# A change to a kernel

A Trainium2 kernel in Tile for eight cores. Each change is traced through the code before it is run; then its result is given, and at the end why.

## The inputs

From the reference program:

~~~python
D_MODEL = 1024
BATCH = 1
SEQ = 1024
DEPTH = 1
D_MIX = D_MODEL
HY_WIDTH = D_MIX // 4
LRU_WIDTH = D_MIX // 4
MLA_HEADS = 8
MLA_V_DIM = (D_MIX - HY_WIDTH - LRU_WIDTH) // MLA_HEADS
MLA_NOPE_DIM = MLA_V_DIM
MLA_ROPE_DIM = MLA_V_DIM // 2
MLA_KV_LORA = 4 * MLA_V_DIM
MLA_Q_LORA = 12 * MLA_V_DIM
ROPE_THETA = 10000.0
Q_BLOCK = 128
HY_ORDER = 2
HY_SHORT_CONV = 3
HY_POS_EMB = 33
HY_FILTER_FFN = 64
HY_FAST_DECAY = 0.3
HY_SLOW_DECAY = 1.5
HY_DECAY_TARGET = 1e-2
LRU_BLOCKS = 4
LRU_BLOCK_WIDTH = LRU_WIDTH // LRU_BLOCKS
LRU_CONV = 4
LRU_C = 8.0
N_EXPERTS = 16
EC_CAPACITY_FACTOR = 2
EXPERT_FF = D_MODEL
EPS = 1e-5
IN_SIZES = [(HY_ORDER + 1) * HY_WIDTH, LRU_WIDTH, LRU_WIDTH, MLA_Q_LORA, MLA_KV_LORA, MLA_ROPE_DIM]
N_IN = sum(IN_SIZES)
IN_SPLITS = [int(v) for v in np.cumsum(IN_SIZES)[:-1]]
kernel_name = "hybrid_hyena_rglru_mla_ecmoe_encoder"
F32 = jnp.float32
~~~

The reference program's inputs, by name, type and shape, before any split over the cores:

~~~text
x: bfloat16 [1, 1024, 1024]
ln_in_g: bfloat16 [1024]
ln_in_b: bfloat16 [1024]
w_in: bfloat16 [1, 1024, 2336]
hy_conv_w: bfloat16 [1, 3, 768]
hy_conv_b: bfloat16 [1, 768]
hy_ffn_w1: bfloat16 [1, 33, 64]
hy_ffn_b1: bfloat16 [1, 64]
hy_sin_f1: bfloat16 [1, 64]
hy_ffn_w2: bfloat16 [1, 64, 64]
hy_ffn_b2: bfloat16 [1, 64]
hy_sin_f2: bfloat16 [1, 64]
hy_ffn_w3: bfloat16 [1, 64, 1024]
hy_skip: bfloat16 [1, 2, 256]
lru_conv_w: bfloat16 [1, 4, 256]
lru_conv_b: bfloat16 [1, 256]
lru_wa: bfloat16 [1, 2, 4, 64, 64]
lru_ba: bfloat16 [1, 2, 256]
lru_wx: bfloat16 [1, 2, 4, 64, 64]
lru_bx: bfloat16 [1, 2, 256]
lru_lambda: bfloat16 [1, 2, 256]
mla_q_norm_g: bfloat16 [1, 768]
mla_w_uq: bfloat16 [1, 768, 768]
mla_kv_norm_g: bfloat16 [1, 256]
mla_w_ukv: bfloat16 [1, 256, 1024]
group_norm_g: bfloat16 [1, 1024]
w_out: bfloat16 [1, 1024, 1024]
ln_mix_g: bfloat16 [1, 1024]
ln_mix_b: bfloat16 [1, 1024]
router_w: bfloat16 [1, 1024, 16]
exp_w_gate: bfloat16 [1, 16, 1024, 1024]
exp_w_up: bfloat16 [1, 16, 1024, 1024]
exp_w_down: bfloat16 [1, 16, 1024, 1024]
ln_ffn_g: bfloat16 [1, 1024]
ln_ffn_b: bfloat16 [1, 1024]
~~~

## The kernel

This version passes the check below. Parts that the changes do not touch are left out, as marked.

~~~python
import numpy as np
import ml_dtypes
from concourse import bass, mybir
NC8 = ("core_a", "core_b", "hbm")
PAIR = ("core_a", "core_b")
GRP = [list(range(8))]
DT = mybir.dt
BF, FH, F32, I32 = DT.bfloat16, DT.float16, DT.float32, DT.int32
OP = mybir.AluOpType
ACT = mybir.ActivationFunctionType
ALPHA = 2.0 ** 0.25
EPS = 1e-5
def input_shard_spec():
    return {
        "x": (None, NC8, None),
        "exp_w_gate": (None, NC8, None, None),
        "exp_w_up": (None, NC8, None, None),
        "exp_w_down": (None, NC8, None, None),
        "hy_skip": (None, None, NC8),
        "lru_ba": (None, None, NC8),
        "lru_bx": (None, None, NC8),
        "lru_lambda": (None, None, NC8),
# ... lines 23 to 27 left out
def _tables():
# ... lines 29 to 31 left out
    th = np.pi / 1024 * np.outer(n + 0.5, n + 0.5)
# ... lines 33 to 61 left out
    freqs = np.linspace(1e-4, 15, 16, dtype=f4)[None, :]
    ang = (2.0 * np.pi * ti * freqs / 1024).astype(f4)
    z = np.concatenate([t, np.cos(ang), -np.sin(ang)], axis=-1).astype(f4)
    zh = z.astype(bf)
# ... lines 66 to 75 left out
    pc = np.zeros((8, 128, 320), f4)
    pb = np.zeros((8, 64, 96), f4)
    for c in range(8):
        w_ = win[:, 32 * c:32 * c + 32]
        w_ = np.concatenate([w_[idx], w_[1023 - idx]], axis=0)
        pc[c, :, 0:256] = w_.reshape(8, 128, 32).transpose(1, 0, 2).reshape(128, 256)
        tk = slice(128 * c, 128 * c + 128)
        pc[c, :, 256:288] = np.concatenate([co[tk], co[tk]], -1)
        pc[c, :, 288:320] = np.concatenate([-si[tk], si[tk]], -1)
        o = 32 * (c % 2)
        pb[c, :, 0:64] = np.eye(64)
        pb[c, o:o + 32, 64:96] = np.eye(32)
    return qt, fc, bc.astype(hf), zs, pc, pb.astype(hf)
def kernel(tc, ins, outs, dbg=None):
    nc = tc.nc
    V, S, G, T, D = nc.vector, nc.scalar, nc.gpsimd, nc.tensor, nc.sync
# ... lines 92 to 94 left out
    def dump(name, ap):
        if dbg is not None:
            dbg(name, ap)
    def after(inst, dep, sync=True):
        tc.add_manual_dep(inst.ins, dep.ins.name, mybir.DependencyInfo(
            mybir.DependencyClass.Sync if sync else mybir.DependencyClass.NoSync, mybir.DependencyReason.DATA),
            reason="pace")
        return inst
# ... lines 103 to 105 left out
    blk = nc.s_assert_within(pid // 2, 0, 3)
    def mm(out, lhsT, rhs, start=True, stop=True):
        return T.matmul(out, lhsT=lhsT, rhs=rhs, start=start, stop=stop)
    cp = tc.sbuf_pool(name="const", bufs=1)
    cp_ = cp.__enter__()
    wp = tc.sbuf_pool(name="expw", bufs=1)
    wp_ = wp.__enter__()
    def ct(shape, dt, name, pool=None):
        return (pool or cp_).tile(shape, dt, name=name)
# ... lines 115 to 117 left out
    def big():
        cnt[0] += 1
        return pp.tile([128, 1024], F32, name="big%d" % cnt[0], tag="big", bufs=2)
    def sml():
        cnt[0] += 1
        return pp.tile([128, 512], F32, name="sml%d" % cnt[0], tag="sml", bufs=4)
    fc = ct([128, 512], F32, "fc")
    bc = ct([128, 144], FH, "bc")
    pc = ct([128, 320], F32, "pc")
    idf, iota, um = fc[:, 0:128], fc[:, 128:256], fc[:, 256:384]
    cst, ebase = fc[:, 416:448].rearrange("p (k g) -> p k g", g=8), fc[:, 402:410]
    idb, mskq, mskg = bc[:, 0:128], bc[:, 128:130], bc[:, 130:133]
    epsT = ct([128, 8], F32, "epsT")
    V.memset(epsT[:], -0.5)
    ones_b = ct([128, 1], FH, "ones_b")
    V.memset(ones_b[:], 1.0)
    x1 = ct([128, 1024], F32, "x1")
    Wg = [ct([128, 8, 1024], BF, "Wg%d" % e, wp_) for e in range(2)]
    al_cm = tc.sbuf_pool(name="al", bufs=1, side="right", reuse_waits="tile")
    al = al_cm.__enter__()
    pl_cm = tc.sbuf_pool(name="pl", bufs=1, side="right", reuse_waits="tile")
    pl = pl_cm.__enter__()
    pa_cm = tc.sbuf_pool(name="pa", bufs=1, side="right", reuse_waits="tile")
    pa = pa_cm.__enter__()
    P_ = lambda shape, dt, name, tag=None: pl.tile(shape, dt, name=name, **(dict(tag=tag) if tag else {}))
    A = lambda shape, dt, name, tag=None: pa.tile(shape, dt, name=name, **(dict(tag=tag) if tag else {}))
    L = lambda shape, dt, name, tag=None: al.tile(shape, dt, name=name, **(dict(tag=tag) if tag else {}))
    def s4(shape, dt, name):
        return pa.tile(shape, dt, name=name, tag="s4", bufs=2)
    def s2(shape, dt, name):
        return pa.tile(shape, dt, name=name, tag="s2", bufs=5)
    xt = A([128, 1024], BF, "xt")
    D.dma_start(out=xt[:], in_=ins["x"][0])
    vt = A([48, 128], BF, "vt")
    V.memset(vt[:], 0.0)
    S.dma_start(out=bc[:], in_=bc_d[:, :])
    S.dma_start(out=vt[0:8, :], in_=ins["ln_in_g"][:].rearrange("(a p) -> a p", p=128))
    S.dma_start(out=vt[8:16, :], in_=ins["ln_in_b"][:].rearrange("(a p) -> a p", p=128))
    lmb = A([128, 1], BF, "lmb")
    for h in range(2):
        G.dma_start(out=lmb[64 * h:64 * h + 64, :], in_=ins["lru_lambda"][0].rearrange("d (c o) -> (d c) o", o=1))
    zs = s4([33, 2, 1024], BF, "zs")
    D.dma_start(out=zs[:], in_=zs_d[:, :, :])
    w1t = A([33, 64], BF, "w1t")
    D.dma_start(out=w1t[:], in_=ins["hy_ffn_w1"][0])
    vf = A([4, 128], BF, "vf")
    for i, k in enumerate(["hy_ffn_b1", "hy_sin_f1", "hy_ffn_b2", "hy_sin_f2"]):
        G.dma_start(out=vf[i:i + 1, :].rearrange("o (a b) -> o a b", a=2),
                    in_=ins[k][0:1, None, :].broadcast_to([1, 2, 64]))
    w2b = A([64, 64], BF, "w2b")
    D.dma_start(out=w2b[:], in_=ins["hy_ffn_w2"][0])
    wsel = A([128, 8, 352], BF, "wsel")
    wiv = ins["w_in"][0].rearrange("(c p) n -> p c n", p=128)
    D.dma_start(out=wsel[:, :, 192:320], in_=wiv[:, :, bass.ds(pid * 128 + 1280, 128)])
    w3t = A([64, 4, 32], BF, "w3t")
    w3v = ins["hy_ffn_w3"][0].rearrange("j (g n) -> j g n", n=256)
    D.dma_start(out=w3t[:], in_=w3v[:, :, bass.ds(pid * 32, 32)])
    D.dma_start(out=pc[:], in_=pc_d[bass.ds(pid, 1)].rearrange("o p f -> (o p) f"))
    D.dma_start(out=wsel[:, :, 96:160], in_=wiv[:, :, bass.ds(blk * 64 + 768, 64)])
    D.dma_start(out=wsel[:, :, 160:192], in_=wiv[:, :, bass.ds(pid * 32 + 1024, 32)])
    D.dma_start(out=fc[:], in_=fc_d[:, :])
    D.dma_start(out=wsel[:, :, 320:352], in_=wiv[:, :, 2304:2336])
    for g in range(3):
        D.dma_start(out=wsel[:, :, 32 * g:32 * g + 32], in_=wiv[:, :, bass.ds(pid * 32 + 256 * g, 32)])
    qt = P_([128, 2, 4, 512], FH, "qt")
    ORD = [[slice(None), slice(None, None, -1)], [slice(None, None, -1), slice(None)]]
# ... lines 184 to 186 left out
    def stats(src, name, pool):
        st = pool.tile([128, 2, 6], F32, name=name + "st")
        for h in range(2):
            V.bn_stats(out=st[:, h, :], in_=src[:, 512 * h:512 * h + 512])
        mv = pool.tile([128, 2], F32, name=name + "mv")
        V.bn_aggr(out=mv[:], in_=st[:])
        rs = pool.tile([128, 1], F32, name=name + "rs")
        V.tensor_scalar_add(rs[:], mv[:, 1:2], EPS)
        G.tensor_tensor(out=rs[:], in0=rs[:], in1=epsT[:, 0:1], op=OP.pow)
        return mv, rs
    def columns(src, n, name):
        ps = sml()
        mm(ps[:, 0:n], src[0:n, :], idb[0:n, 0:n])
        out = ct([128, n], F32, name)
        V.tensor_copy(out[:], ps[:, 0:n])
        return out
    sp = A([128, 8], F32, "sp")
# ... lines 204 to 206 left out
    V.tensor_scalar(out=sp[:, 0:1], in0=lam, scalar1=-1.0, scalar2=0.0, op0=OP.mult, op1=OP.max)
    V.tensor_scalar_mul(sp[:, 1:2], lam, -1.0)
    V.tensor_tensor(out=sp[:, 1:2], in0=sp[:, 1:2], in1=lam, op=OP.min)
    G.tensor_tensor(out=sp[:, 1:2], in0=sp[:, 7:8], in1=sp[:, 1:2], op=OP.pow)
    S.activation(out=sp[:, 1:2], in_=sp[:, 1:2], func=ACT.Ln, bias=1.0)
    V.tensor_tensor(out=sp[:, 0:1], in0=sp[:, 0:1], in1=sp[:, 1:2], op=OP.add)
    V.tensor_scalar_mul(sp[:, 2:3], sp[:, 0:1], 4.0)
    V.tensor_scalar_mul(sp[:, 3:4], sp[:, 0:1], -4.0)
    S.activation(out=sp[:, 1:2], in_=sp[:, 7:8], func=ACT.Sin)
    mv, rs = stats(xt, "l0", pa)
    vc = columns(vt, 16, "vc")
    xn = A([128, 1024], FH, "xn")
# ... lines 219 to 231 left out
    def bcast(out, src, pat, gates=()):
        kw = dict(repeat=pat) if " S " not in pat.split("->")[0] else dict(rearrange=pat)
        with tc.collective(replica_groups=GRP, shared_outs=[out], sems=1) as cc:
            inc = cc.remote_dma_broadcast_einops(out, src, remote_sem=cc.sems[0], **kw)
            trig = [i for i in nc.cur_bb.bb.instructions if "RemoteDMABroadcast" in type(i).__name__ or "RemoteDMABroadcast" in str(i)[:120]][-1]
            for g in gates:
                m_ = G.memset(g, 0.0)
                tc.add_manual_dep(m_.ins, trig.name, mybir.DependencyInfo(
                    mybir.DependencyClass.NoSync, mybir.DependencyReason.DATA), reason="after the send")
            cc.wait_inc(cc.sems[0], inc, acquire=[out])
# ... lines 242 to 244 left out
    D.dma_start(out=wuq, in_=ins["mla_w_uq"][0].rearrange("(r p) n -> p r n", p=128))
    D.dma_start(out=wuk, in_=ins["mla_w_ukv"][0].rearrange("(r p) n -> p r n", p=128))
    vu = A([48, 128], BF, "vu")
    G.memset(vu[:], 0.0)
    G.dma_start(out=vu[8:14, :], in_=ins["mla_q_norm_g"][0].rearrange("(r a) -> r a", a=128))
    G.dma_start(out=vu[14:16, :], in_=ins["mla_kv_norm_g"][0].rearrange("(r a) -> r a", a=128))
    for i, k in enumerate(["lru_ba", "lru_bx"]):
        G.dma_start(out=vu[16 + i:17 + i, :].rearrange("o (h d c) -> o h d c", h=2, d=2),
                    in_=ins[k][:, None, :, :].broadcast_to([1, 2, 2, 32]))
    hw = ins["hy_conv_w"][0].rearrange("j (g n) -> j g n", n=256)
    D.dma_start(out=vu[0:3, 0:96].rearrange("j (g n) -> j g n", g=3), in_=hw[:, :, bass.ds(pid * 32, 32)])
    G.dma_start(out=vu[3:7, 0:64], in_=ins["lru_conv_w"][0])
    G.dma_start(out=vu[7:8, 0:64], in_=ins["lru_conv_b"][0:1, :])
    Dj = [P_([97, 96], BF, "Dj%d" % j) for j in range(3)]
    D.dma_start(out=Dj[1][96:97, :].rearrange("o (g n) -> o g n", g=3),
                in_=ins["hy_conv_b"][0:1].rearrange("o (g n) -> o g n", n=256)[:, :, bass.ds(pid * 32, 32)])
    pbt = A([64, 96], FH, "pbt")
    D.dma_start(out=pbt[:], in_=pb_d[bass.ds(pid, 1)].rearrange("o p f -> (o p) f"))
    wgt = A([64, 128], BF, "wgt")
    for i, k in enumerate(["lru_wa", "lru_wx"]):
        D.dma_start(out=wgt[:, 64 * i:64 * i + 64].rearrange("p (a b) -> p a b", a=2),
                    in_=ins[k][0, :, 0].rearrange("d j k -> j d k")[:, :, bass.ds(par * 32, 32)])
    skb = P_([128, 64], BF, "skb")
    G.dma_start(out=skb[:], in_=ins["hy_skip"][0].rearrange("o c -> (o c)")[None, :].broadcast_to([128, 64]))
# ... lines 269 to 272 left out
    G.dma_start(out=gsb[0:1, :, 0:32], in_=gn[0:1, 0:256].rearrange("o (r a) -> o r a", a=32))
    G.dma_start(out=gsb[1:2, :, 32:64], in_=gn[0:1, 256:512].rearrange("o (r a) -> o r a", a=32))
    G.dma_start(out=gsb[2:3, :, 64:128], in_=gn[0:1, 512:1024].rearrange("o (r a) -> o r a", a=64))
# ... lines 276 to 278 left out
    TWO_PI = float(2 * np.pi)
    MAGIC = float(1.5 * 2 ** 23)
    vfc = columns(vf, 4, "vfc")
    def sin_layer(ps, bcol, fcol, name, h):
        fs = pa.tile([128, 2], F32, name=name + "fs")
        V.tensor_scalar_mul(fs[:, 0:1], vfc[:, fcol:fcol + 1], 1.0 / TWO_PI)
        V.tensor_tensor(out=fs[:, 1:2], in0=fs[:, 0:1], in1=vfc[:, bcol:bcol + 1], op=OP.mult)
        uk = s4([128, 2, 512], F32, name + "uk")
        u, k = uk[:, 0, :], uk[:, 1, :]
        V.tensor_scalar(out=u, in0=ps, scalar1=fs[:, 0:1], scalar2=fs[:, 1:2], op0=OP.mult, op1=OP.add)
        V.tensor_scalar(out=k, in0=u, scalar1=MAGIC, scalar2=MAGIC, op0=OP.add, op1=OP.subtract)
        V.tensor_tensor(out=u, in0=u, in1=k, op=OP.subtract)
        S.activation(out=h[:], in_=u, func=ACT.Sin, scale=TWO_PI * (1 - 1e-6))
        return h
# ... lines 293 to 313 left out
    FR = P_([128, 2, 4, 128], F32, "FR")
    FG = P_([128, 4, 2, 128], FH, "FG")
    for h in range(2):
        ps = sml()
# ... lines 318 to 322 left out
        wv = pc[:, 128 * h:128 * h + 128].rearrange("p (t c) -> p t c", c=32)
        V.tensor_tensor(out=FR[:, h].rearrange("p t (g c) -> p t g c", c=32),
                        in0=ps[:].rearrange("p (t g c) -> p t g c", t=4, c=32),
                        in1=wv[:, :, None, :].broadcast_to([128, 4, 4, 32]), op=OP.mult)
    G.tensor_tensor(out=FG[:, :, 0, :], in0=FR[:, 0], in1=FR[:, 1], op=OP.add)
    G.tensor_tensor(out=FG[:, 0:2, 1, :], in0=FR[:, 0, 0:2], in1=FR[:, 1, 0:2], op=OP.subtract)
    G.tensor_tensor(out=FG[:, 2:4, 1, :], in0=FR[:, 1, 2:4], in1=FR[:, 0, 2:4], op=OP.subtract)
# ... lines 330 to 332 left out
    V.tensor_tensor(out=hb0s[:], in0=hb0[:, 0:64], in1=skb[:], op=OP.subtract)
    V.tensor_scalar_mul(hb0s[:], hb0s[:], -1.0 / 32)
    vcu = columns(vu, 19, "vcu")
# ... lines 336 to 341 left out
    def project(c0, n, h):
        ps = sml()
        for c in range(8):
            mm(ps[0:n, :].rearrange("p (r t) -> p r t", r=4), wsel[:, c, c0:c0 + n],
               xTa[:, 4 * h:4 * h + 4, c, :], c == 0, c == 7)
        return ps
    cqT = A([128, 1024], FH, "cqT")
    for h in range(2):
        ps = project(192, 128, h)
# ... lines 351 to 353 left out
    D.dma_start(out=qt[:].rearrange("p a b c -> p (a b c)"), in_=qt_d[:, :])
# ... lines 355 to 360 left out
    xg = A([32, 1024], FH, "xg")
    for h in range(2):
        ps = project(96, 96, h)
# ... lines 364 to 369 left out
    def project_hy(p_, o_, h):
        ps = project(0, 96, h)
        e_ = 511 * (1 - h)
        S.copy(p_[0:96, 1:513], (ps[0:96, ::-1] if h else ps[0:96, :]))
        S.copy(o_[0:96, 513:514], ps[0:96, e_:e_ + 1])
# ... lines 375 to 379 left out
    V.tensor_tensor(out=kr[:, 1, :], in0=kr[:, 0, :], in1=cc_, op=OP.mult)
    V.tensor_tensor(out=kr[:, 2, :].rearrange("p (a b) -> p a b", a=2),
                    in0=kr[:, 0, :].rearrange("p (a b) -> p a b", a=2)[:, ::-1, :],
                    in1=ss_.rearrange("p (a b) -> p a b", a=2), op=OP.mult)
    V.tensor_tensor(out=pay[:, :, 160:192], in0=kr[:, 1:2, :].broadcast_to([128, 8, 32]),
                    in1=kr[:, 2:3, :].broadcast_to([128, 8, 32]), op=OP.add)
# ... lines 386 to 389 left out
    S.activation(out=csq[:], in_=cqR[:], func=ACT.Square)
# ... lines 391 to 395 left out
    V.tensor_tensor(out=rr[:], in0=prs[:, 0:2], in1=fc[:, 400:402], op=OP.add)
# ... lines 397 to 408 left out
    qa = A([128, 2, 8, 32], FH, "qa")
    S.activation(out=qs[:], in_=qn, func=ACT.Copy, scale=rr[:, 0:1])
    V.tensor_scalar_mul(pay[:].rearrange("p h (g w) -> p h g w", w=96)[:, :, 1:3, 0:64],
                        pkv[:].rearrange("p (h g d) -> p h g d", g=2, d=64), rr[:, 1:2])
    qsi = G.tensor_copy(pay[:, :, 0:64], qs[:, :, 0:64])
    V.tensor_tensor(out=qa[:, 0].rearrange("p h (a b) -> p h a b", a=2),
                    in0=qs[:, :, 64:96].rearrange("p h (a b) -> p h a b", a=2)[:, :, ::-1, :],
                    in1=ss_.rearrange("p (a b) -> p a b", a=2)[:, None].broadcast_to([128, 8, 2, 16]), op=OP.mult)
    V.tensor_tensor(out=qa[:, 1], in0=qs[:, :, 64:96], in1=cc_[:, None, :].broadcast_to([128, 8, 32]), op=OP.mult)
    V.tensor_tensor(out=pay[:, :, 64:96], in0=qa[:, 0], in1=qa[:, 1], op=OP.add)
    qkv = L([128, 8, 264], FH, "qkv", "qkv")
    wo = L([128, 8, 1024], BF, "wo", "w16")
    G.memset(qkv[:, :, 256:257], 1.0)
    bcast(qkv[:, :, 0:256], pay[:, :, 0:256], A2A, gates=[Wg[0][0:1, 0, 0:1], Wg[0][0:1, 1, 0:1], Wg[0][0:1, 2, 0:1], wo[0:1, 0, 0:1], wo[32:33, 0, 0:1], wo[64:65, 0, 0:1]])
    yT = L([128, 1024], FH, "yT")
    xc = A([64, 1024], FH, "xc")
    for h in range(2):
        ps = sml()
        for j in range(4):
            mm(ps[0:64, :], Lj[:, j, :], p_lr[:, j + 512 * h:j + 512 * h + 512], j == 0, j == 3)
        S.activation(out=xc[:, 512 * h:512 * h + 512], in_=ps[0:64, :], func=ACT.Identity, bias=vcu[0:64, 7:8])
    xcr = xc[:, ::-1]
    pga, pgx, pxf = sml(), sml(), sml()
    for h in range(2):
        for d in range(2):
            m_ = (xcr if d else xc)[:, 512 * h:512 * h + 512]
            q_ = slice(64 * h + 32 * d, 64 * h + 32 * d + 32)
            mm(pga[q_, :], wgt[:, 32 * d:32 * d + 32], m_)
            mm(pgx[q_, :], wgt[:, 64 + 32 * d:96 + 32 * d], m_)
            mm(pxf[q_, :], pbt[:, 64:96], m_)
    th = s2([128, 512], F32, "th")
    thx = s2([128, 512], F32, "thx")
    S.activation(out=th[:], in_=pga[:], func=ACT.Tanh, scale=0.5, bias=sp[:, 4:5])
    S.activation(out=thx[:], in_=pgx[:], func=ACT.Tanh, scale=0.5, bias=sp[:, 5:6])
    V.scalar_tensor_tensor(out=thx[:], in0=thx[:], scalar=1.0, in1=pxf[:], op0=OP.add, op1=OP.mult)
    aa = s2([128, 512], F32, "aa")
    S.activation(out=aa[:], in_=th[:], func=ACT.Exp, scale=sp[:, 3:4], bias=sp[:, 3:4])
    S.activation(out=th[:], in_=th[:], func=ACT.Tanh, scale=sp[:, 2:3], bias=sp[:, 2:3])
    ww = s2([128, 512], F32, "ww")
    S.activation(out=ww[:], in_=aa[:], func=ACT.Square)
    V.scalar_tensor_tensor(out=ww[:], in0=ww[:], scalar=1.0, in1=th[:], op0=OP.add, op1=OP.mult)
    ge = s4([32, 1024], F32, "ge")
    after(G.tensor_tensor(out=ge[:], in0=xg[:], in1=xg[:], op=OP.mult), qsi, False)
    G.tensor_scalar(out=ge[:], in0=ge[:], scalar1=0.044715, scalar2=1.0, op0=OP.mult, op1=OP.add)
    G.tensor_tensor(out=ge[:], in0=ge[:], in1=xg[:], op=OP.mult)
    S.activation(out=ge[:], in_=ge[:], func=ACT.Tanh, scale=float(np.sqrt(2 / np.pi)))
    G.tensor_scalar(out=ge[:], in0=ge[:], scalar1=0.5, scalar2=0.5, op0=OP.mult, op1=OP.add)
    G.tensor_tensor(out=ge[:], in0=ge[:], in1=xg[:], op=OP.mult)
    S.activation(out=ww[:], in_=ww[:], func=ACT.Sqrt, scale=0.25)
    V.tensor_tensor(out=ww[:], in0=ww[:], in1=thx[:], op=OP.mult)
    hs = s2([128, 512], F32, "hs")
    ini = A([128, 1], F32, "ini")
    V.tensor_tensor_scan(out=hs[0:64, :], data0=aa[0:64, :], data1=ww[0:64, :], initial=0.0, op0=OP.mult, op1=OP.add)
    V.tensor_copy(ini[64:128, :], hs[0:64, 511:512])
    V.tensor_tensor_scan(out=hs[64:128, :], data0=aa[64:128, :], data1=ww[64:128, :], initial=ini[64:128, :],
                         op0=OP.mult, op1=OP.add)
    def lru_out():
        hsh = s2([128, 512], FH, "hsh")
        V.tensor_copy(hsh[:], hs[:])
        ply = (sml(), sml())
        for h in range(2):
            o_ = ply[h][0:32, :]
            mm(o_, idb[:, 64 * h:64 * h + 32], hsh[:], True, False)
            mm(o_, idb[:, 96 - 64 * h:128 - 64 * h], hsh[:, ::-1], False, True)
            V.tensor_tensor(out=yT[32:64, 512 * h:512 * h + 512], in0=o_, in1=ge[:, 512 * h:512 * h + 512], op=OP.mult)
    gb0 = s4([128, 2, 1024], BF, "gb0")
    for i, k in enumerate(["ln_in_g", "ln_in_b"]):
        D.dma_start(out=gb0[:, i, :], in_=ins[k][:][None, :].broadcast_to([128, 1024]))
    after(G.tensor_tensor(out=x1[:], in0=xn[:], in1=gb0[:, 0, :], op=OP.mult), qsi, False)
    G.tensor_tensor(out=x1[:], in0=x1[:], in1=gb0[:, 1, :], op=OP.add)
    qT = L([100, 1024], FH, "qT", "qT")
    kT = L([100, 1024], FH, "kT", "kT")
    m8 = L([128, 8], FH, "m8")
    yat = L([128, 8, 64], FH, "yat")
    PT = L([128, 8, 1024], FH, "PT", "t16")
    G.memset(kT[96:100, :], -1.0)
    def attention():
        for dst, off in ((qT, 0), (kT, 96)):
            pt = sml()
            ptb = pt[:].bitcast(FH)
            for r in range(8):
                T.transpose(ptb[0:96, 128 * r:128 * r + 128], qkv[:, r, off:off + 96], idb)
            (V.tensor_copy if off else S.copy)(dst[0:96, :], ptb[0:96, :])
            yield
        def scores(qb):
            ps = big()
            for h in range(2):
                mm(ps[:, 512 * h:512 * h + 512], qT[0:96, 128 * qb:128 * qb + 128], kT[0:96, 512 * h:512 * h + 512])
            V.reduce_max(out=m8[:, qb:qb + 1], in_=ps[:], axis=mybir.AxisListType.X)
        def maxima(h):
            pm = sml()
            pmb = pm[:].bitcast(FH)
            T.transpose(pmb[0:4, 0:128], m8[:, 4 * h:4 * h + 4], idb)
            V.tensor_tensor(out=qT[96:100, 512 * h:512 * h + 512].rearrange("p (a b) -> p a b", a=4),
                            in0=pmb[0:4, None, 0:128].broadcast_to([4, 4, 128]), in1=bdmv, op=OP.mult)
        def probs(h, kb):
            ps = sml()
            mm(ps[:], kT[:, 128 * kb:128 * kb + 128], qT[:, 512 * h:512 * h + 512])
            S.activation(out=PT[:, kb, 512 * h:512 * h + 512], in_=ps[:], func=ACT.Exp)
        def values(h, q, po):
            qb = 4 * h + q
            for kb in range(8):
                mm(po[:, 128 * q:128 * q + 65], PT[:, kb, 128 * qb:128 * qb + 128], qkv[:, kb, 192:257], kb == 0, kb == 7)
        def out(h, po):
            pov = po[:].rearrange("p (q d) -> p q d", d=128)
            ri = L([128, 4], F32, "ri%d" % h)
            V.reciprocal(ri[:], pov[:, :, 64])
            V.tensor_tensor(out=yat[:, 4 * h:4 * h + 4, :], in0=pov[:, :, 0:64],
                            in1=ri[:, :, None].broadcast_to([128, 4, 64]), op=OP.mult)
        def trans(h):
            pt = sml()
            ptb = pt[:].bitcast(FH)
            for q in range(4):
                T.transpose(ptb[0:64, 128 * q:128 * q + 128], yat[:, 4 * h + q, :], idb)
            S.copy(yT[64:128, 512 * h:512 * h + 512], ptb[0:64, 0:512])
        for qb in range(4):
            scores(qb)
            yield
        scores(4)
        yield
        maxima(0)
        yield
        for i in range(4):
            probs(0, 2 * i)
            yield
            probs(0, 2 * i + 1)
            if i < 3:
                scores(5 + i)
            yield
        maxima(1)
        yield
        po = sml()
        for i in range(4):
            probs(1, 2 * i)
            probs(1, 2 * i + 1)
            yield
            values(0, i, po)
            yield
        out(0, po)
        yield
        po = sml()
        for i in range(4):
            values(1, i, po)
        out(1, po)
        trans(0)
        yield
        trans(1)
        yield
    KA = P_([128, 2, 4, 2, 64], F32, "KA")
    KB = P_([128, 2, 4, 2, 64], F32, "KB")
    spt = P_([128, 4, 8, 64], F32, "spt")
    def spectra():
        for kb in range(4):
            ps = sml()
            for a in range(2):
                for b in range(4):
                    mm(ps[:, 256 * a:256 * a + 256].rearrange("p (s g) -> p s g", s=2), qt[:, a, b, 128 * kb:128 * kb + 128],
                       FG[:, b, ORD[a][kb // 2], :], b == 0, b == 3)
                if a:
                    V.tensor_tensor(out=spt[:, kb], in0=ps[:].rearrange("p (g c) -> p g c", g=8),
                                    in1=cst[:, kb, :, None].broadcast_to([128, 8, 64]), op=OP.mult)
                yield
        sv = spt[:].rearrange("p k (a s g) (o c) -> p k a s g o c", a=2, s=2, o=2)
        kv = lambda K, o, a: K[:, o, :, a, :].rearrange("p k (s c) -> p k s c", s=2)
        for o in range(2):
            G.tensor_tensor(out=kv(KA, o, 1), in0=sv[:, :, 0, :, 1, o, :], in1=sv[:, :, 1, :, 1, o, :], op=OP.add)
            G.tensor_copy(KB[:, o, :, 0, :], KA[:, o, :, 1, :])
            G.tensor_tensor(out=kv(KA, o, 0), in0=sv[:, :, 0, :, 0, o, :], in1=sv[:, :, 1, :, 0, o, :], op=OP.add)
            G.tensor_tensor(out=kv(KA, o, 0), in0=kv(KA, o, 0),
                            in1=hb0s[:, None, None, 32 * o:32 * o + 32].broadcast_to([128, 4, 2, 32]), op=OP.add)
            G.tensor_copy(KB[:, o, :, 1, :], KA[:, o, :, 0, :])
    kk = lambda j: 97 if j == 1 else 96
    hg = P_([128, 2, 4, 64], F32, "hg")
    yh = P_([128, 2, 4, 32], FH, "yh")
    def hyena():
        zs_ = P_([128, 2, 4, 32], F32, "zs0")
        zz = P_([128, 4, 2, 32], FH, "zz")
        for sl in range(2):
            pz = sml()
            pzv = pz[:].rearrange("p (t c) -> p t c", c=128)
            for b in range(4):
                c0 = 256 * (b % 2)
                for j in (1, 0, 2):
                    fwd = (b < 2) == (sl == 0)
                    a0 = c0 + j + sl if fwd else c0 + 3 - sl - j
                    mm(pzv[:, b, 0:96], (p_hy if fwd else p_hr)[0:kk(j), a0:a0 + 255:2], Dj[j][0:kk(j), :], j == 1, j == 2)
            V.tensor_copy(zs_[:, sl], pzv[:, :, 64:96])
            V.tensor_scalar_mul(hg[:, sl], pzv[:, :, 0:64], 1.0 / 64)
            yield
        V.tensor_tensor(out=zz[:, :, 0, :], in0=zs_[:, 0], in1=zs_[:, 1], op=OP.add)
        V.tensor_tensor(out=zz[:, :, 1, :], in0=zs_[:, 0], in1=zs_[:, 1], op=OP.subtract)
        yield
        for o in range(2):
            ab = sml()
            abv = ab[:].rearrange("p (k a c) -> p k a c", k=4, a=2)
            for kb in range(4):
                for a in range(2):
                    for b in range(4):
                        mm(abv[:, kb, a].rearrange("p (s c) -> p s c", s=2), qt[:, a, b, 128 * kb:128 * kb + 128],
                           zz[:, b, ORD[a][kb // 2], :], b == 0, b == 3)
                if kb % 2:
                    yield "gap" if kb == 3 else None
            tt = P_([128, 2, 4, 2, 64], F32, "tt%d" % o, "tt")
            V.tensor_tensor(out=tt[:, 0], in0=abv, in1=KA[:, o], op=OP.mult)
            V.tensor_tensor(out=tt[:, 1], in0=abv, in1=KB[:, o], op=OP.mult)
            Y = P_([128, 4, 2, 2, 32], FH, "Y%d" % o, "Y")
            yv = Y[:].rearrange("p k a s c -> p k a (s c)")
            V.tensor_tensor(out=yv[:, :, 0], in0=tt[:, 0, :, 0], in1=tt[:, 0, :, 1], op=OP.add)
            V.tensor_tensor(out=yv[:, :, 1], in0=tt[:, 1, :, 1], in1=tt[:, 1, :, 0], op=OP.subtract)
            yield "gap"
            py = sml()
            P = py[:, 0:256].rearrange("p (t s c) -> p t s c", s=2, c=32)
            for b in range(4):
                for a in range(2):
                    for kb in range(4):
                        mm(P[:, b], qt[:, a, kb, 128 * b:128 * b + 128], Y[:, kb, a, ORD[a][kb // 2], :],
                           kb == 0 and a == 0, kb == 3 and a == 1)
                if b == 1:
                    yield
            pys = P_([128, 4, 32], F32, "pys%d" % o, "pys")
            V.tensor_copy(pys[:], P[:, :, 1])
            zo_ = P_([128, 2, 4, 32], F32, "zo_%d" % o, "zo_")
            V.tensor_tensor(out=zo_[:, 0], in0=P[:, :, 0], in1=pys[:], op=OP.add)
            V.tensor_tensor(out=zo_[:, 1], in0=P[:, :, 0], in1=pys[:], op=OP.subtract)
            V.tensor_tensor(out=(yh if o else zo_)[:], in0=zo_[:], in1=hg[:, :, :, 32 * o:32 * o + 32], op=OP.mult)
            if o == 0:
                zz = P_([128, 4, 2, 32], FH, "zz1")
                V.tensor_tensor(out=zz[:, :, 0, :], in0=zo_[:, 0], in1=zo_[:, 1], op=OP.add)
                V.tensor_tensor(out=zz[:, :, 1, :], in0=zo_[:, 0], in1=zo_[:, 1], op=OP.subtract)
            yield "gap"
        pt = sml()
        ptb = pt[:].bitcast(FH)
        for sl in range(2):
            for b in range(4):
                T.transpose(ptb[0:32, 512 * sl + 128 * b:512 * sl + 128 * b + 128], yh[:, sl, b, :], idb)
        yr = yT[0:32, ::-1]
        V.tensor_copy(yT[0:32, 0:511:2], ptb[0:32, 0:256])
        V.tensor_copy(yr[:, 1:512:2], ptb[0:32, 256:512])
        V.tensor_copy(yr[:, 0:511:2], ptb[0:32, 512:768])
        V.tensor_copy(yT[0:32, 1:512:2], ptb[0:32, 768:1024])
        yield
    def step(g, n=1):
        r = None
        for _ in range(n):
            r = next(g, "end")
            if r is not None:
                break
        return r
    with tc.manual_schedule(engines={mybir.EngineType.PE}):
        att, spec, hy = attention(), spectra(), hyena()
        step(hy, 3)
        step(spec, 5)
        step(att, 2)
        for i in range(6):
            step(att, 1)
            step(spec, 1)
        while step(spec, 1) != "end":
            pass
        lru_out()
        r = None
        while True:
            a_ = step(att, 2 if r == "gap" else 1)
            r = step(hy, 2) if r != "end" else r
            if a_ == "end" and r == "end":
                break
    dump("yT", yT[:])
    pa_cm.__exit__(None, None, None)
    wov = ins["w_out"][0]
    D.dma_start(out=wo[0:32], in_=wov[0:256].rearrange("(r p) n -> p r n", p=32))
    D.dma_start(out=wo[32:64], in_=wov[256:512].rearrange("(r p) n -> p r n", p=32))
    D.dma_start(out=wo[64:128], in_=wov[512:1024].rearrange("(r p) n -> p r n", p=64))
    bl_cm = tc.sbuf_pool(name="bl", bufs=1, reuse_waits="tile")
    bl = bl_cm.__enter__()
    Wu = [ct([128, 8, 1024], BF, "Wu%d" % e, bl) for e in range(2)]
    gbc = ct([128, 4, 1024], BF, "gbc", bl)
    rwb = ct([128, 8, 16], BF, "rwb", bl)
    chain = []
    def load_w(Ws, ks):
        for W, k in zip(Ws, ks):
            for e in range(2):
                wv = ins[k][0, e].rearrange("(c p) f -> p c f", p=128)
                for q in range(8):
                    i_ = D.dma_start(out=W[e][:, q:q + 1, :], in_=wv[:, q:q + 1, :])
                    if len(chain) >= 3:
                        after(i_, chain[-3])
                    chain.append(i_)
    D.dma_start(out=rwb[:], in_=ins["router_w"][0].rearrange("(c p) e -> p c e", p=128))
    load_w((Wg,), ("exp_w_gate",))
    for i, k in enumerate(["ln_mix_g", "ln_mix_b", "ln_ffn_g", "ln_ffn_b"]):
        D.dma_start(out=gbc[:, i, :], in_=ins[k][0:1, :].broadcast_to([128, 1024]))
    load_w((Wu,), ("exp_w_up",))
    pl_cm.__exit__(None, None, None)
    bl2_cm = tc.sbuf_pool(name="bl2", bufs=1, reuse_waits="tile")
    bl2 = bl2_cm.__enter__()
    Wd = [ct([128, 8, 1024], BF, "Wd%d" % e, bl2) for e in range(2)]
    x2h = ct([128, 1024], FH, "x2h", bl2)
    load_w((Wd,), ("exp_w_down",))
    yR = L([128, 8, 128], FH, "yR", "qT")
    bcast(yR[:], yT[:].rearrange("p (s t) -> p s t", s=8), A2A)
    ysq = L([128, 8, 128], BF, "ysq", "kT")
    zb = L([128, 1024], F32, "zb", "qkv")
    st1 = L([128, 2, 6], F32, "st1")
    yn = L([128, 8, 128], FH, "yn")
    with tc.manual_schedule(engines={mybir.EngineType.PE}):
        warm2 = sml()
        def warm(n):
            for i in range(n):
                mm(warm2[:], idb, yT[:, 512 * (i % 2):512 * (i % 2) + 512])
        warm(6)
        V.tensor_tensor(out=ysq[:], in0=yR[:], in1=yR[:], op=OP.mult)
# ... lines 719 to 724 left out
        G.tensor_tensor(out=g3[:], in0=g3[:], in1=epsT[:, 0:3], op=OP.pow)
# ... lines 726 to 744 left out
    def finish_stats(st, pool, name):
        mv = pool.tile([128, 2], F32, name=name + "mv")
        V.bn_aggr(out=mv[:], in_=st[:])
        rs = pool.tile([128, 1], F32, name=name + "rs")
        V.tensor_scalar_add(rs[:], mv[:, 1:2], EPS)
        G.tensor_tensor(out=rs[:], in0=rs[:], in1=epsT[:, 0:1], op=OP.pow)
        return mv, rs
# ... lines 752 to 759 left out
    al_cm.__exit__(None, None, None)
    pb_cm = tc.sbuf_pool(name="pb", bufs=1, side="right", reuse_waits="tile")
    pb = pb_cm.__enter__()
    B = lambda shape, dt, name, tag=None: pb.tile(shape, dt, name=name, **(dict(tag=tag) if tag else {}))
# ... lines 764 to 844 left out
    def dispatch(e):
        for q in range(2):
            ps = sml()
            for i in range(4):
                d = 4 * q + i
                for tb in range(8):
                    mm(ps[:, 128 * i:128 * i + 128], x2a[:, tb, 128 * d:128 * d + 128], Sg[e][:, tb, :], tb == 0, tb == 7)
            (S.copy if q else V.tensor_copy)(xe[:, e, 4 * q:4 * q + 4, :].rearrange("p a b -> p (a b)"), ps[:])
    gcol = B([128, 2], F32, "gcol")
    ST = [B([128, 1024], FH, "ST%d" % e) for e in range(2)]
    def unsort(e):
        pgc = sml()
        for tb in range(8):
            mm(pgc[:, 0:2], Sg[e][:, tb, :], ahl[:, e, tb, :], tb == 0, tb == 7)
        V.reduce_sum(out=gcol[:, e:e + 1], in_=pgc[:, 0:2], axis=mybir.AxisListType.X)
        pst = sml()
        pstb = pst[:].bitcast(FH)
        for tb in range(8):
            T.transpose(pstb[:, 128 * tb:128 * tb + 128], Sg[e][:, tb, :], idb)
        V.tensor_copy(ST[e][:], pstb[:])
    hd = [B([128, 1024], FH, "hd%d" % e) for e in range(2)]
    ye = [B([128, 1024], FH, "ye%d" % e) for e in range(2)]
    def gate_up(e):
        pgt_, pup = big(), big()
        for W, ps in ((Wg[e], pgt_), (Wu[e], pup)):
            for f in range(8):
                for d in range(8):
                    mm(ps[:, 128 * f:128 * f + 128], W[:, d, 128 * f:128 * f + 128], xe[:, e, d, :], d == 0, d == 7)
        for h in range(2):
            cs = slice(512 * h, 512 * h + 512)
            S.activation(out=hd[e][:, cs], in_=pgt_[:, cs], func=ACT.Silu)
            V.tensor_tensor(out=hd[e][:, cs], in0=hd[e][:, cs], in1=pup[:, cs], op=OP.mult)
    def down(e, h):
        cs = slice(512 * h, 512 * h + 512)
        pdn = sml()
        for f in range(8):
            mm(pdn[:], hd[e][:, 128 * f:128 * f + 128], Wd[e][:, f, cs], f == 0, f == 7)
        S.activation(out=ye[e][:, cs], in_=pdn[:], func=ACT.Copy, scale=gcol[:, e:e + 1])
# ... lines 883 to 931 left out
~~~

## The check

Each version is built for the chip and then run in the instruction-level simulator with its race detector on. The run must end, and the outputs must be finite and agree with the reference within bounds. A version can fail by a data race, a semaphore race, a deadlock, NaN or inf, wrong values, a read of memory that it has not written, or a refusal by the build. The simulator fills memory that was never written with NaN and refuses most reads of bytes that still belong to an earlier tile. Tile gives a tile its slot at its first write; tiles of one tag take their slots in the order in which the code first writes them, while other ready work may be reordered; a deadlock over slots is found when the kernel is built.

## Change 1, to the kernel above

~~~diff
--- before.py
+++ after.py
@@ -84,7 +84,7 @@
         pc[c, :, 288:320] = np.concatenate([-si[tk], si[tk]], -1)
         o = 32 * (c % 2)
         pb[c, :, 0:64] = np.eye(64)
-        pb[c, o:o + 32, 64:96] = np.eye(32)
+        pb[c, o:o + 32, 64:96] = 0.5 * np.eye(32)
     return qt, fc, bc.astype(hf), zs, pc, pb.astype(hf)
 def kernel(tc, ins, outs, dbg=None):
     nc = tc.nc
@@ -133,6 +133,7 @@
     V.memset(ones_b[:], 1.0)
     x1 = ct([128, 1024], F32, "x1")
     Wg = [ct([128, 8, 1024], BF, "Wg%d" % e, wp_) for e in range(2)]
+    Wu = [ct([128, 8, 1024], BF, "Wu0", wp_)]
     al_cm = tc.sbuf_pool(name="al", bufs=1, side="right", reuse_waits="tile")
     al = al_cm.__enter__()
     pl_cm = tc.sbuf_pool(name="pl", bufs=1, side="right", reuse_waits="tile")
@@ -426,45 +427,49 @@
         ps = sml()
         for j in range(4):
             mm(ps[0:64, :], Lj[:, j, :], p_lr[:, j + 512 * h:j + 512 * h + 512], j == 0, j == 3)
-        S.activation(out=xc[:, 512 * h:512 * h + 512], in_=ps[0:64, :], func=ACT.Identity, bias=vcu[0:64, 7:8])
+        V.tensor_scalar_add(xc[:, 512 * h:512 * h + 512], ps[0:64, :], vcu[0:64, 7:8])
     xcr = xc[:, ::-1]
-    pga, pgx, pxf = sml(), sml(), sml()
-    for h in range(2):
-        for d in range(2):
-            m_ = (xcr if d else xc)[:, 512 * h:512 * h + 512]
-            q_ = slice(64 * h + 32 * d, 64 * h + 32 * d + 32)
-            mm(pga[q_, :], wgt[:, 32 * d:32 * d + 32], m_)
-            mm(pgx[q_, :], wgt[:, 64 + 32 * d:96 + 32 * d], m_)
-            mm(pxf[q_, :], pbt[:, 64:96], m_)
     th = s2([128, 512], F32, "th")
     thx = s2([128, 512], F32, "thx")
-    S.activation(out=th[:], in_=pga[:], func=ACT.Tanh, scale=0.5, bias=sp[:, 4:5])
-    S.activation(out=thx[:], in_=pgx[:], func=ACT.Tanh, scale=0.5, bias=sp[:, 5:6])
-    V.scalar_tensor_tensor(out=thx[:], in0=thx[:], scalar=1.0, in1=pxf[:], op0=OP.add, op1=OP.mult)
     aa = s2([128, 512], F32, "aa")
-    S.activation(out=aa[:], in_=th[:], func=ACT.Exp, scale=sp[:, 3:4], bias=sp[:, 3:4])
-    S.activation(out=th[:], in_=th[:], func=ACT.Tanh, scale=sp[:, 2:3], bias=sp[:, 2:3])
     ww = s2([128, 512], F32, "ww")
-    S.activation(out=ww[:], in_=aa[:], func=ACT.Square)
-    V.scalar_tensor_tensor(out=ww[:], in0=ww[:], scalar=1.0, in1=th[:], op0=OP.add, op1=OP.mult)
     ge = s4([32, 1024], F32, "ge")
     after(G.tensor_tensor(out=ge[:], in0=xg[:], in1=xg[:], op=OP.mult), qsi, False)
     G.tensor_scalar(out=ge[:], in0=ge[:], scalar1=0.044715, scalar2=1.0, op0=OP.mult, op1=OP.add)
     G.tensor_tensor(out=ge[:], in0=ge[:], in1=xg[:], op=OP.mult)
-    S.activation(out=ge[:], in_=ge[:], func=ACT.Tanh, scale=float(np.sqrt(2 / np.pi)))
-    G.tensor_scalar(out=ge[:], in0=ge[:], scalar1=0.5, scalar2=0.5, op0=OP.mult, op1=OP.add)
-    G.tensor_tensor(out=ge[:], in0=ge[:], in1=xg[:], op=OP.mult)
-    S.activation(out=ww[:], in_=ww[:], func=ACT.Sqrt, scale=0.25)
-    V.tensor_tensor(out=ww[:], in0=ww[:], in1=thx[:], op=OP.mult)
+    def lru_gates():
+        pga, pgx, pxf = sml(), sml(), sml()
+        for h in range(2):
+            for d in range(2):
+                m_ = (xcr if d else xc)[:, 512 * h:512 * h + 512]
+                q_ = slice(64 * h + 32 * d, 64 * h + 32 * d + 32)
+                mm(pga[q_, :], wgt[:, 32 * d:32 * d + 32], m_)
+                mm(pgx[q_, :], wgt[:, 64 + 32 * d:96 + 32 * d], m_)
+                mm(pxf[q_, :], pbt[:, 64:96], m_)
+        S.activation(out=th[:], in_=pga[:], func=ACT.Tanh, scale=0.5, bias=sp[:, 4:5])
+        S.activation(out=thx[:], in_=pgx[:], func=ACT.Tanh, scale=0.5, bias=sp[:, 5:6])
+        V.scalar_tensor_tensor(out=thx[:], in0=thx[:], scalar=1.0, in1=pxf[:], op0=OP.add, op1=OP.mult)
+        S.activation(out=aa[:], in_=th[:], func=ACT.Exp, scale=sp[:, 3:4], bias=sp[:, 3:4])
+        S.activation(out=th[:], in_=th[:], func=ACT.Tanh, scale=sp[:, 2:3], bias=sp[:, 2:3])
+        S.activation(out=ww[:], in_=aa[:], func=ACT.Square)
+        S.activation(out=ge[:], in_=ge[:], func=ACT.Tanh, scale=float(np.sqrt(2 / np.pi)))
+    def lru_gelu():
+        G.tensor_tensor(out=ww[:], in0=ww[:], in1=thx[:], op=OP.mult)
+        G.tensor_scalar(out=ge[:], in0=ge[:], scalar1=0.5, scalar2=0.5, op0=OP.mult, op1=OP.add)
+        G.tensor_tensor(out=ge[:], in0=ge[:], in1=xg[:], op=OP.mult)
     hs = s2([128, 512], F32, "hs")
     ini = A([128, 1], F32, "ini")
-    V.tensor_tensor_scan(out=hs[0:64, :], data0=aa[0:64, :], data1=ww[0:64, :], initial=0.0, op0=OP.mult, op1=OP.add)
-    V.tensor_copy(ini[64:128, :], hs[0:64, 511:512])
-    V.tensor_tensor_scan(out=hs[64:128, :], data0=aa[64:128, :], data1=ww[64:128, :], initial=ini[64:128, :],
-                         op0=OP.mult, op1=OP.add)
+    def lru_sqrt():
+        V.scalar_tensor_tensor(out=ww[:], in0=ww[:], scalar=1.0, in1=th[:], op0=OP.add, op1=OP.mult)
+        S.activation(out=ww[:], in_=ww[:], func=ACT.Sqrt)
+    def lru_scan():
+        V.tensor_tensor_scan(out=hs[0:64, :], data0=aa[0:64, :], data1=ww[0:64, :], initial=0.0, op0=OP.mult, op1=OP.add)
+        V.tensor_copy(ini[64:128, :], hs[0:64, 511:512])
+        V.tensor_tensor_scan(out=hs[64:128, :], data0=aa[64:128, :], data1=ww[64:128, :], initial=ini[64:128, :],
+                             op0=OP.mult, op1=OP.add)
     def lru_out():
         hsh = s2([128, 512], FH, "hsh")
-        V.tensor_copy(hsh[:], hs[:])
+        S.copy(hsh[:], hs[:])
         ply = (sml(), sml())
         for h in range(2):
             o_ = ply[h][0:32, :]
@@ -474,8 +479,17 @@
     gb0 = s4([128, 2, 1024], BF, "gb0")
     for i, k in enumerate(["ln_in_g", "ln_in_b"]):
         D.dma_start(out=gb0[:, i, :], in_=ins[k][:][None, :].broadcast_to([128, 1024]))
-    after(G.tensor_tensor(out=x1[:], in0=xn[:], in1=gb0[:, 0, :], op=OP.mult), qsi, False)
-    G.tensor_tensor(out=x1[:], in0=x1[:], in1=gb0[:, 1, :], op=OP.add)
+    chain = []
+    def load_w(W, k, e):
+        wv = ins[k][0, e].rearrange("(c p) f -> p c f", p=128)
+        for q in range(8):
+            i_ = D.dma_start(out=W[:, q:q + 1, :], in_=wv[:, q:q + 1, :])
+            if len(chain) >= 3:
+                after(i_, chain[-3])
+            chain.append(i_)
+    load_w(Wg[0], "exp_w_gate", 0)
+    load_w(Wu[0], "exp_w_up", 0)
+    load_w(Wg[1], "exp_w_gate", 1)
     qT = L([100, 1024], FH, "qT", "qT")
     kT = L([100, 1024], FH, "kT", "kT")
     m8 = L([128, 8], FH, "m8")
@@ -524,16 +538,12 @@
         for qb in range(4):
             scores(qb)
             yield
-        scores(4)
-        yield
         maxima(0)
         yield
         for i in range(4):
             probs(0, 2 * i)
-            yield
             probs(0, 2 * i + 1)
-            if i < 3:
-                scores(5 + i)
+            scores(4 + i)
             yield
         maxima(1)
         yield
@@ -592,8 +602,8 @@
                     fwd = (b < 2) == (sl == 0)
                     a0 = c0 + j + sl if fwd else c0 + 3 - sl - j
                     mm(pzv[:, b, 0:96], (p_hy if fwd else p_hr)[0:kk(j), a0:a0 + 255:2], Dj[j][0:kk(j), :], j == 1, j == 2)
-            V.tensor_copy(zs_[:, sl], pzv[:, :, 64:96])
-            V.tensor_scalar_mul(hg[:, sl], pzv[:, :, 0:64], 1.0 / 64)
+            S.copy(zs_[:, sl], pzv[:, :, 64:96])
+            S.mul(hg[:, sl], pzv[:, :, 0:64], 1.0 / 64)
             yield
         V.tensor_tensor(out=zz[:, :, 0, :], in0=zs_[:, 0], in1=zs_[:, 1], op=OP.add)
         V.tensor_tensor(out=zz[:, :, 1, :], in0=zs_[:, 0], in1=zs_[:, 1], op=OP.subtract)
@@ -607,7 +617,7 @@
                         mm(abv[:, kb, a].rearrange("p (s c) -> p s c", s=2), qt[:, a, b, 128 * kb:128 * kb + 128],
                            zz[:, b, ORD[a][kb // 2], :], b == 0, b == 3)
                 if kb % 2:
-                    yield "gap" if kb == 3 else None
+                    yield
             tt = P_([128, 2, 4, 2, 64], F32, "tt%d" % o, "tt")
             V.tensor_tensor(out=tt[:, 0], in0=abv, in1=KA[:, o], op=OP.mult)
             V.tensor_tensor(out=tt[:, 1], in0=abv, in1=KB[:, o], op=OP.mult)
@@ -615,7 +625,7 @@
             yv = Y[:].rearrange("p k a s c -> p k a (s c)")
             V.tensor_tensor(out=yv[:, :, 0], in0=tt[:, 0, :, 0], in1=tt[:, 0, :, 1], op=OP.add)
             V.tensor_tensor(out=yv[:, :, 1], in0=tt[:, 1, :, 1], in1=tt[:, 1, :, 0], op=OP.subtract)
-            yield "gap"
+            yield
             py = sml()
             P = py[:, 0:256].rearrange("p (t s c) -> p t s c", s=2, c=32)
             for b in range(4):
@@ -626,7 +636,7 @@
                 if b == 1:
                     yield
             pys = P_([128, 4, 32], F32, "pys%d" % o, "pys")
-            V.tensor_copy(pys[:], P[:, :, 1])
+            S.copy(pys[:], P[:, :, 1])
             zo_ = P_([128, 2, 4, 32], F32, "zo_%d" % o, "zo_")
             V.tensor_tensor(out=zo_[:, 0], in0=P[:, :, 0], in1=pys[:], op=OP.add)
             V.tensor_tensor(out=zo_[:, 1], in0=P[:, :, 0], in1=pys[:], op=OP.subtract)
@@ -635,15 +645,15 @@
                 zz = P_([128, 4, 2, 32], FH, "zz1")
                 V.tensor_tensor(out=zz[:, :, 0, :], in0=zo_[:, 0], in1=zo_[:, 1], op=OP.add)
                 V.tensor_tensor(out=zz[:, :, 1, :], in0=zo_[:, 0], in1=zo_[:, 1], op=OP.subtract)
-            yield "gap"
+            yield
         pt = sml()
         ptb = pt[:].bitcast(FH)
         for sl in range(2):
             for b in range(4):
                 T.transpose(ptb[0:32, 512 * sl + 128 * b:512 * sl + 128 * b + 128], yh[:, sl, b, :], idb)
         yr = yT[0:32, ::-1]
-        V.tensor_copy(yT[0:32, 0:511:2], ptb[0:32, 0:256])
-        V.tensor_copy(yr[:, 1:512:2], ptb[0:32, 256:512])
+        S.copy(yT[0:32, 0:511:2], ptb[0:32, 0:256])
+        S.copy(yr[:, 1:512:2], ptb[0:32, 256:512])
         V.tensor_copy(yr[:, 0:511:2], ptb[0:32, 512:768])
         V.tensor_copy(yT[0:32, 1:512:2], ptb[0:32, 768:1024])
         yield
@@ -654,23 +664,38 @@
             if r is not None:
                 break
         return r
-    with tc.manual_schedule(engines={mybir.EngineType.PE}):
+    ET = mybir.EngineType
+    with tc.manual_schedule(engines={ET.PE, ET.DVE, ET.Activation, ET.Pool}):
         att, spec, hy = attention(), spectra(), hyena()
+        step(att, 3)
         step(hy, 3)
-        step(spec, 5)
+        step(att, 1)
+        lru_gates()
+        step(spec, 2)
+        step(att, 1)
+        step(spec, 2)
+        lru_sqrt()
+        step(att, 1)
+        step(spec, 4)
+        lru_gelu()
+        step(spec, 1)
+        step(att, 5)
+        step(hy, 2)
+        step(att, 1)
+        step(hy, 1)
+        step(att, 4)
+        lru_scan()
+        step(hy, 2)
+        lru_out()
         step(att, 2)
-        for i in range(6):
-            step(att, 1)
-            step(spec, 1)
-        while step(spec, 1) != "end":
-            pass
-        lru_out()
-        r = None
-        while True:
-            a_ = step(att, 2 if r == "gap" else 1)
-            r = step(hy, 2) if r != "end" else r
-            if a_ == "end" and r == "end":
-                break
+        step(hy, 3)
+        step(att, 3)
+        step(hy, 2)
+        step(att, 1)
+        step(hy, 2)
+        step(att, 9)
+        G.tensor_tensor(out=x1[:], in0=xn[:], in1=gb0[:, 0, :], op=OP.mult)
+        G.tensor_tensor(out=x1[:], in0=x1[:], in1=gb0[:, 1, :], op=OP.add)
     dump("yT", yT[:])
     pa_cm.__exit__(None, None, None)
     wov = ins["w_out"][0]
@@ -679,30 +704,20 @@
     D.dma_start(out=wo[64:128], in_=wov[512:1024].rearrange("(r p) n -> p r n", p=64))
     bl_cm = tc.sbuf_pool(name="bl", bufs=1, reuse_waits="tile")
     bl = bl_cm.__enter__()
-    Wu = [ct([128, 8, 1024], BF, "Wu%d" % e, bl) for e in range(2)]
+    Wu.append(ct([128, 8, 1024], BF, "Wu1", bl))
     gbc = ct([128, 4, 1024], BF, "gbc", bl)
     rwb = ct([128, 8, 16], BF, "rwb", bl)
-    chain = []
-    def load_w(Ws, ks):
-        for W, k in zip(Ws, ks):
-            for e in range(2):
-                wv = ins[k][0, e].rearrange("(c p) f -> p c f", p=128)
-                for q in range(8):
-                    i_ = D.dma_start(out=W[e][:, q:q + 1, :], in_=wv[:, q:q + 1, :])
-                    if len(chain) >= 3:
-                        after(i_, chain[-3])
-                    chain.append(i_)
     D.dma_start(out=rwb[:], in_=ins["router_w"][0].rearrange("(c p) e -> p c e", p=128))
-    load_w((Wg,), ("exp_w_gate",))
     for i, k in enumerate(["ln_mix_g", "ln_mix_b", "ln_ffn_g", "ln_ffn_b"]):
         D.dma_start(out=gbc[:, i, :], in_=ins[k][0:1, :].broadcast_to([128, 1024]))
-    load_w((Wu,), ("exp_w_up",))
+    load_w(Wu[1], "exp_w_up", 1)
     pl_cm.__exit__(None, None, None)
     bl2_cm = tc.sbuf_pool(name="bl2", bufs=1, reuse_waits="tile")
     bl2 = bl2_cm.__enter__()
     Wd = [ct([128, 8, 1024], BF, "Wd%d" % e, bl2) for e in range(2)]
     x2h = ct([128, 1024], FH, "x2h", bl2)
-    load_w((Wd,), ("exp_w_down",))
+    for e in range(2):
+        load_w(Wd[e], "exp_w_down", e)
     yR = L([128, 8, 128], FH, "yR", "qT")
     bcast(yR[:], yT[:].rearrange("p (s t) -> p s t", s=8), A2A)
     ysq = L([128, 8, 128], BF, "ysq", "kT")
~~~

### Trace

1. The diff, in order.
 - `pb[c, o:o + 32, 64:96]` becomes `0.5 * np.eye(32)`; it reaches `pbt[:, 64:96]`.
 - `Wu0` (16 KiB per partition) moves to pool `expw`.
 - The `xc` bias add moves from S to V.
 - The LRU work is split into `lru_gates`, `lru_gelu`, `lru_sqrt` and `lru_scan`. Tags `s2` (5), `s4` (2) and `sml` (4) are involved. `Sqrt` loses `scale=0.25`, and `ww*thx` goes to G.
 - The `hsh` cast moves to S.
 - `load_w` moves up and loads `Wg[0]`, `Wu[0]`, `Wg[1]` early. The `x1` products move to the end of the schedule.
 - `attention` changes its yields and score order; `hyena` drops `"gap"` and puts several copies on S.
 - The manual schedule covers PE, DVE, Activation and Pool, with hand-written step counts.
 - `Wu1` stays in `bl`; the later loads are rewritten.

2. The factor of one half. Before: `sqrt(0.25*w)*(tanh+1)*x`, which is 0.5·sqrt(w)·(tanh+1)·x. Now `mm(pxf[q_, :], pbt[:, 64:96], m_)` gives 0.5·x and `S.activation(out=ww[:], in_=ww[:], func=ACT.Sqrt)` gives sqrt(w). The product is the same, and 0.5 is exact in fp16. Among the printed lines `pbt[:, 64:96]` has only this reader; left-out lines may use `pbt`, and no guess is made. The values agree.

3. The new operands. `V.tensor_scalar_add(xc..., ps[0:64, :], vcu[0:64, 7:8])` has one PSUM tensor and a per-partition fp32 scalar, and writes SBUF. Row 7 of `vu` is the conv bias, so column 7 is the same bias the activation took. `S.copy` and `S.mul` read PSUM, any dtype being readable there per the Trainium skill's PSUM page, and write SBUF. `yr[:, 1:512:2]` is a ScalarE output with a step of -2, which is an element step along the partition. `G.tensor_tensor(out=ww...)` has `ww` and `thx` in SBUF, so GpSimd touches no PSUM. `hsh` is fp32 to fp16 within SBUF.

4. Does each generator run to its end? `attention` yields: 2 (qT, kT), 4 scores, 1 maxima, 4 probs, 1 maxima, 8 in the probs/values loop, 1 after `out(0)`, 1 after `trans(0)`, 1 after `trans(1)`: 23. The steps are 3, 1, 1, 1, 5, 1, 4, 2, 3, 1, 9, with running sums 3, 4, 5, 6, 11, 12, 16, 18, 21, 22, then to 23 and "end". `spectra` has 8 yields plus a tail; steps 2+2+4+1 = 9, so the tail that writes `KA` and `KB` runs. `hyena` yields 2+1, then 5 per order, then 1: 14. Steps 3, 2, 1, 2, 3, 2, 2 sum to 15. `"gap"` is gone, so `step` cannot stop early. All the work is emitted.

5. Are values emitted before their readers? Segment 3 of att is `scores(0)`, after qT and kT in segments 1 and 2. `maxima(0)` is segment 7 and needs `m8[:, 0:4]`, from segments 3 to 6. `scores(4 + i)` for i = 0..3 lie in segments 8 to 11, and `maxima(1)` in segment 12 reads `m8[:, 4:8]`. `probs(0, ...)` reads rows 96:100 of `qT` from `maxima(0)` and of `kT` from `G.memset(kT[96:100, :], -1.0)`. `values(0, i, po)` starts in segment 14, when all of `PT[:, :, 0:512]` exists; `values(1, ...)` is in segment 22, after `probs(1, 7)` in segment 19. The order holds.

6. The hyena side. Segment 6 is the first reader of `KA` and `KB`, emitted after `step(spec, 1)` ran the tail. `zz` comes from segment 3, and `zz1` from segment 8 before segment 9. `yh` is written in segment 13 and transposed in 14. The tags `tt`, `Y`, `pys` and `zo_` have one slot each: the second `Y` is written in segment 11, after PE's reads in segments 7 and 8. Closed.

7. LRU order: gates, sqrt, gelu, scan, out. `ww` is written by `Square` in gates, by V then S in sqrt, by G in gelu, then read by the scan. `th` receives its second Tanh in gates, before sqrt reads it. `ge` gets the three G operations ahead of the schedule, Tanh in gates, the remaining G operations in gelu, and is read in `lru_out`. No read precedes its write.

8. Can `sml` run out, now that four engines hold program order? A cycle would need a fifth live tile whose predecessors' readers are emitted later.
 - `lru_gates`: three tiles, with att after segment 4 and hy after segment 3 holding none. Three live.
 - Each `step(spec, 2)` opens and finishes one `ps`, and `step(spec, 4)` two in turn; with `step(att, 1)` between, none is left open.
 - hy segments 4 and 5 leave `ab` open; att segment 12 adds `pm`. Two live. Segment 6 reads `ab` out.
 - att segments 13 to 16: `po` first written in 14, plus one `ps` at a time, up to two prob tiles before ACT reads them. Three at most.
 - hy 7 and 8 open and close `py` beside `po`; `lru_out` adds two `ply`. Three live.
 - hy 9 to 11: `ab` with `po`; segment 21 reads `po` out; segment 22 has the second `po` and `pt`.
Every fifth allocation has its release emitted earlier, so no slot cycle arises. `big` holds one score tile per segment, read by its `reduce_max` right away; two slots suffice.

9. `s2` and `s4`. Among the printed lines, `s2` first writes go th, thx, aa, ww, hs, hsh. `hsh` is the sixth of these and takes the slot of `th`, whose last read is in `lru_sqrt`, well before `lru_out`. For `s4`, `ge` is first written by G before `gb0`; `gb0` takes the other slot, and no later `s4` tile appears in print. `gb0` and `xn` are read by the last G products, before `pa_cm.__exit__`. `x1` is in `const`. No tile waits for one that needs it.

10. The early weight loads. The gates memset `Wg[0][0:1, 0..2, 0:1]`, and `load_w(Wg[0], ...)` then writes `Wg[0][:, 0:1, :]` first. The overlap makes DMAs q = 0, 1, 2 wait for those memsets, and `after(i_, chain[-3])` hangs q = 3 on q = 0, and so on over `Wu[0]` and `Wg[1]`. The memsets depend on the send's trigger, not on any later load. Could SP block itself? The DMAs feeding the send stand earlier in the code, and so does `gb0`; wo, rwb and gbc come after and feed nothing these loads need. Queue order is not relied on for completion: the DMA page says only the semaphore gives that, and the dependency is a Sync one. No cycle.

11. Names. `Wu` is a list of one, then `Wu.append(...)` puts `Wu1` at index 1 before `load_w(Wu[1], "exp_w_up", 1)` and before `gate_up`. `Wd[e]` is loaded for e = 0 and 1. `chain` and `load_w` are defined before every printed call. Each half of each weight has one load.

12. Space. The added 16 KiB lives while `pa`, `pl` and `al` are open. `expw` is 48 KiB. The printed tiles of `pl` come to about 42 KiB, those of `al` to about 46 KiB (w16 and t16 being 16 KiB each). The printed part of `pa` adds about 40 KiB and `const` about 8 KiB: some 184 KiB of roughly 208. Several `pa` tiles are in left-out lines, so the total cannot be formed; a doubt remains. Afterwards `bl` is 16 KiB smaller, so later totals do not change.

13. Forecast. No certain fault was found. What remains open is the unseen part of the SBUF sum and the reversed ScalarE store. The riskiest new access is the gate matmuls' three `sml` tiles inside a four-engine fixed order, closed by the `S.activation` and `V.scalar_tensor_tensor` reads in `lru_gates` itself, with no other `sml` tile open there. The version is expected to pass.

Verdict before the run: it passes the check (chance of passing: 82 in 100).

### Result

The version passed the check.

## Why change 1 passed

A near version read memory that it had not written, or went out of bounds:

~~~text
concourse.bass_interp.WorkerFailure: Worker process crashed during simulation: 1 (exit code 1), 2 (exit code 1), 3 (exit code 1), 4 (exit code 1), 5 (exit code 1), 6 (exit code 1), 7 (exit code 1), 8 (exit code 1)
Worker 1 raised RuntimeError: Attempt to read data for sbuf tensor yT_505 (id: 71) accessed memory that's partially uninitialized
(The other workers' errors are in this exception's `raised`, and on stderr.)
~~~

From that version to this one (the hunks that bear on the fault; 5 others are left out):

~~~diff
--- before.py
+++ after.py
@@ -606,5 +618,5 @@
                            zz[:, b, ORD[a][kb // 2], :], b == 0, b == 3)
                 if kb % 2:
-                    yield "gap" if kb == 3 else None
+                    yield
             tt = P_([128, 2, 4, 2, 64], F32, "tt%d" % o, "tt")
             V.tensor_tensor(out=tt[:, 0], in0=abv, in1=KA[:, o], op=OP.mult)
@@ -614,5 +626,5 @@
             V.tensor_tensor(out=yv[:, :, 0], in0=tt[:, 0, :, 0], in1=tt[:, 0, :, 1], op=OP.add)
             V.tensor_tensor(out=yv[:, :, 1], in0=tt[:, 1, :, 1], in1=tt[:, 1, :, 0], op=OP.subtract)
-            yield "gap"
+            yield
             py = sml()
             P = py[:, 0:256].rearrange("p (t s c) -> p t s c", s=2, c=32)
@@ -634,5 +646,5 @@
                 V.tensor_tensor(out=zz[:, :, 0, :], in0=zo_[:, 0], in1=zo_[:, 1], op=OP.add)
                 V.tensor_tensor(out=zz[:, :, 1, :], in0=zo_[:, 0], in1=zo_[:, 1], op=OP.subtract)
-            yield "gap"
+            yield
         pt = sml()
         ptb = pt[:].bitcast(FH)
~~~

The place where it could most easily have broken is the hand-counted schedule, because nothing in the code checks that a generator reached its end. `step` stops at any yield that is not `None`. In this version `hyena` yields `None` 14 times: 2 + 1 + 5 per order + 1. The calls `step(hy, ...)` ask for 3 + 2 + 1 + 2 + 3 + 2 + 2 = 15, so its last segment is emitted, with `V.tensor_copy(yT[0:32, 1:512:2], ...)` and the three other stores to `yT[0:32]`.

The near version still yielded `"gap"` after segments 5, 6, 8, 10, 11 and 13. No printed hunk changes its hy calls; with the same counts they run segments 1-3, 4-5, 6, 7-8, then 9-10 (the 3 is cut), 11 (the 2 is cut) and 12-13. Segment 14 is never traced, and rows 0:32 of `yT` stay unwritten. That fits "partially uninitialized" for `yT_505`. The reader is not named; likely it is the broadcast of `yT` or a `warm` matmul.

The bare `yield` lines prevent this. The kernel before the change kept `"gap"` safely, because its loop ran until `a_ == "end" and r == "end"`. The rule comes from the code of `step`; the message confirms the unwritten bytes.

The trace in hindsight. The forecast was right. Step 4 decided it: it counted 14 yields against 15 steps and saw that `"gap"` is gone, "so `step` cannot stop early". Step 12 is false in "The printed part of `pa` adds about 40 KiB": the printed tiles come to about 36 KiB (`s2` 10, `s4` 8, `wsel` 5.5, the rest about 13), so the printed sum is nearer 179 than "some 184 KiB". Step 13 named the gate matmuls' slots as the riskiest access; the near version's failure puts it at the step counts. The pass settles the open doubts about SBUF space and the reversed ScalarE store for this check; neither was run on a chip here. Steps 9, 10 and 12 rested partly on left-out lines.

To carry over. When a run-to-end loop over generators is replaced by fixed step counts, count each generator's yields against the steps asked for, and check which yield values make the stepper stop early.
